# A change to a kernel

A Trainium2 kernel in raw Bass. Each change is traced through the code before it is run; then its result is given, and at the end why.

## The inputs

From the reference program:

~~~python
D_MODEL = 2048
BATCH = 1
SEQ = 512
DEPTH = 1
CTX_LEN = 256
GRID_W = 64
N_DIR = 2
D_MIX = D_MODEL
SSD_WIDTH = D_MIX // 2
GDN_WIDTH = D_MIX - SSD_WIDTH
SSD_HEAD_DIM = 64
SSD_HEADS = SSD_WIDTH // SSD_HEAD_DIM
SSD_GROUPS = 2
SSD_HEADS_PER_GROUP = SSD_HEADS // SSD_GROUPS
SSD_STATE = 128
SSD_CONV_DIM = SSD_WIDTH + 2 * SSD_GROUPS * SSD_STATE
GDN_HEAD_DIM = 128
GDN_HEADS = GDN_WIDTH // GDN_HEAD_DIM
GDN_CONV_DIM = 3 * GDN_WIDTH
CONV_K = 5
CHUNK = 128
EPS = 1e-6
OFF_XBC = D_MIX
OFF_DT = OFF_XBC + SSD_CONV_DIM
OFF_QKV = OFF_DT + N_DIR * SSD_HEADS
OFF_BETA = OFF_QKV + GDN_CONV_DIM
OFF_ALPHA = OFF_BETA + N_DIR * GDN_HEADS
IN_DIM = OFF_ALPHA + N_DIR * GDN_HEADS
DEPTH_2 = 2
N_MEM = 256
W_MEM = D_MODEL // 4
W_CONV = (D_MODEL - W_MEM) // 2
W_DIFF = D_MODEL - W_MEM - W_CONV
W_MIX = W_CONV + W_DIFF + W_MEM
CONV_GROUP_DIM = 128
CONV_GROUPS = W_CONV // CONV_GROUP_DIM
CONV_WIDTH = 3
DIFF_V_DIM = 128
DIFF_HALF_DIM = 64
MEM_HEAD_DIM = 128
def setup_inputs(seed=0):
    out = dict(first_inputs(seed))
    for name, value in second_inputs(seed + 1).items():
        if name != "x":
            out[name + "_2"] = value
    return out
def setup_inputs(seed=0):
    import zlib
    import numpy as np
    out = dict(_drawn_inputs(seed))
    spreads = {}
    factors = {'c_ctx': 3.634,
     'b_ada': 3.205,
     'conv_ssd_b': 5.177,
     'ssd_d': 3.224,
     'ssd_norm_w': 2.763,
     'gdn_norm_w': 4.775,
     'conv_b_2': 6.095,
     'diff_q_norm_g_2': 7.679,
     'diff_k_norm_g_2': 8.0,
     'lambda_k2_2': 5.373,
     'diff_head_norm_g_2': 7.5,
     'mem_norm_g_2': 8.0,
     'mem_q_norm_g_2': 8.0,
     'mem_k_norm_g_2': 8.0}
    for name, (base, spread) in spreads.items():
        noise = np.random.default_rng([zlib.crc32(name.encode()), seed]).standard_normal(out[name].shape)
        drawn = base * np.exp(spread * noise) if base else spread * noise
        out[name] = jnp.asarray(drawn.astype(out[name].dtype))
    for name, factor in factors.items():
        out[name] = (out[name] * factor).astype(out[name].dtype)
    return out
~~~

## The kernel

This version passes the check below. Parts that the changes do not touch are left out, as marked.

~~~python
import numpy as np
import concourse.bass as bass
from concourse import mybir
from contextlib import ExitStack
F32 = mybir.dt.float32
F32R = mybir.dt.float32r
BF16 = mybir.dt.bfloat16
ACT = mybir.ActivationFunctionType
ALU = mybir.AluOpType
AX = mybir.AxisListType
P = 128
D = 2048
KT = D // P
LAT, CTX = 512, 256
TOK = LAT + CTX
EPS = 1e-6
GRID = 64
TAPS = 5
SSD_W, SSD_H, SSD_P, SSD_N, SSD_G = 1024, 16, 64, 128, 2
GDN_W, GDN_H = 1024, 8
XBC = SSD_W + 2 * SSD_G * SSD_N
# ... lines 22 to 26 left out
LCH, CCH = LAT // P, CTX // P
# ... lines 28 to 31 left out
LAYERS = 2
W_CONV, W_DIFF, W_MEM = 768, 768, 512
IN2 = 4 * W_CONV + 4 * W_DIFF + 2 * W_MEM
MEMTOK = 256
DH, MH = W_DIFF // P, W_MEM // P
# ... lines 37 to 39 left out
C_ID, C_ONES, C_HALF, C_CUM, C_NEG, C_STRICT, C_LEVEL = 0, 128, 256, 384, 640, 896, 1152
# ... lines 41 to 67 left out
ROWS = [
# ... lines 69 to 74 left out
COL = {}
# ... lines 76 to 78 left out
        COL[_name] = _t * P + _at
        _at += _n
NMOD = 3 * KT
COL["mod"] = len(ROWS) * P
NCOL = COL["mod"] + 2 * NMOD
class Phase:
    def __init__(self, nc, name):
        self.nc, self.name, self.ctx, self.sems = nc, name, ExitStack(), []
    def __enter__(self):
        self.ctx.__enter__()
        return self
    def __exit__(self, *a):
        if self.sems:
            self.nc.clear_and_free_semaphores(self.sems)
            self.nc.all_engine_barrier()
        return self.ctx.__exit__(*a)
    def sb(self, name, shape, dt=F32):
        return self.ctx.enter_context(self.nc.sbuf_tensor(f"{self.name}_{name}", shape, dt))
    def pb(self, name, n=512):
        return self.ctx.enter_context(self.nc.psum_tensor(f"{self.name}_{name}", [P, n], F32))
    def sem(self, name):
        self.sems.append(self.nc.alloc_semaphore(f"{self.name}_{name}"))
        return self.sems[-1]
def bc(ap, n, at):
    v = ap.unsqueeze(at)
# ... lines 104 to 136 stand in the diff
            "gdn_norm_w": dr.gdn_norm_w, "diff_head_norm_g_2": dr.diff_head_norm_g_2,
            "mem_q_norm_g_2": dr.mem_q_norm_g_2, "mem_k_norm_g_2": dr.mem_k_norm_g_2,
            "conv_ssd_w": dr.conv_ssd_w.rearrange("a t (k p) -> (a t k) p", p=P),
            "conv_gdn_w": dr.conv_gdn_w.rearrange("a t (k p) -> (a t k) p", p=P),
            "conv_w_2": dr.conv_w_2.rearrange("a t (k p) -> (a t k) p", p=P),
        }
        for n, v in (("b_ada", dr.b_ada), ("pre_norm_w", dr.pre_norm_w), ("post_norm_w", dr.post_norm_w), ("norm_g_2", dr.norm_g_2),
                     ("mem_norm_g_2", dr.mem_norm_g_2), ("ssd_norm_w", dr.ssd_norm_w),
# ... lines 145 to 176 stand in the diff
                                pool.dma_start(rowt[at:at + n, t, half * 64:half * 64 + 64], src).then_inc(rows_loaded, 16)
# ... lines 178 to 237 stand in the diff
                act.wait_ge(c_loaded, 64)
# ... lines 239 to 257 stand in the diff
            def _(dve):
# ... lines 259 to 309 stand in the diff
        self.stage = ph.sb("stage", [P, deep, uk, 256])
        self.whi = ph.sb("whi", [P, slots, uk, 256], F32R)
        self.wlo = ph.sb("wlo", [P, slots, uk, 256], F32R)
        self.w_loaded = [ph.sem(f"w_loaded{j}") for j in range(deep)]
        self.hi_ready, self.lo_ready = ph.sem("hi_ready"), ph.sem("lo_ready")
        self.unit_done, self.bank_free = ph.sem("unit_done"), ph.sem("bank_free")
        self.lat = [[ph.pb(f"lat{s}{m}") for m in range(2)] for s in range(2)] if banks else None
        self.ctx = [ph.pb(f"ctx{s}") for s in range(2)] if banks and ctx else None
    def load(self, sp, b, pieces, first=False):
        for j in range(self.U):
            if not first or j >= self.deep:
                sp.wait_ge(self.lo_ready, b * self.U + (j - self.deep + 1))
            for at, src in pieces:
                n = src.shape[2]
                sp.dma_start(self.stage[:, j % self.deep, :, at:at + n], src[:, j * self.UK:(j + 1) * self.UK, :])\
                    .then_inc(self.w_loaded[j % self.deep], 16)
    def split_hi(self, act, b, loaded, n=256, first=False, pieces=1, units=None):
        for j in units or range(self.U):
            act.wait_ge(self.w_loaded[j % self.deep], loaded + j // self.deep * (16 * pieces))
            if not first or j >= self.slots:
                act.wait_ge(self.unit_done, b * self.U + (j - self.slots + 1))
            act.activation(self.whi[:, j % self.slots, :, 0:n], self.stage[:, j % self.deep, :, 0:n], ACT.Copy).then_inc(self.hi_ready, 1)
    def split_lo(self, dve, b, n=256, units=None):
        for j in units or range(self.U):
            dve.wait_ge(self.hi_ready, b * self.U + (j + 1))
            dve.tensor_tensor(self.wlo[:, j % self.slots, :, 0:n], self.stage[:, j % self.deep, :, 0:n],
                              self.whi[:, j % self.slots, :, 0:n].bitcast(F32), ALU.subtract).then_inc(self.lo_ready, 1)
    def products(self, pe, b, s, u_hi, u_lo, tiles=2, lat=True, ctx=True, u_ready=None):
        pe.wait_ge(self.bank_free, b + 1)
        for j in range(self.U):
            pe.wait_ge(self.lo_ready, b * self.U + (j + 1))
            for k in range(self.UK):
                kt = j * self.UK + k
                if u_ready is not None:
                    pe.wait_ge(u_ready, kt + 1)
# ... lines 345 to 353 left out
            mm.then_inc(self.unit_done, 1)
class Norm:
    def __init__(self, ph, src, T, outs, x, cols, modulated=False, rs=None):
        self.src, self.T, self.outs, self.x, self.cols, self.modulated, self.given = src, T, outs, x, cols, modulated, rs is not None
# ... lines 358 to 362 left out
        self.banks = [(0, LAT if T > LAT else T)] + ([(LAT, CTX)] if T > LAT else [])
        self.pss = None if self.given else [ph.pb(f"pss{i}") for i in range(len(self.banks))]
        self.ones_loaded, self.x_loaded = ph.sem("ones_loaded"), [ph.sem(f"x_loaded{g}") for g in range(4)]
        self.sq_ready, self.sq_used, self.var_ready = ph.sem("sq_ready"), ph.sem("sq_used"), ph.sem("var_ready")
        self.root_ready, self.scaled, self.moved = ph.sem("root_ready"), ph.sem("scaled"), ph.sem("moved")
        self.round_ready, self.scale_ready, self.u_ready = ph.sem("round_ready"), ph.sem("scale_ready"), ph.sem("u_ready")
    def load(self, sp, dr):
        if not self.given:
            sp.dma_start(self.ones[:], dr.consts[:, C_ONES:C_ONES + P]).then_inc(self.ones_loaded, 16)
        for g in range(4 if self.src is not None else 0):
            x_v = self.src.rearrange("(k p) t -> p k t", p=P)
            sp.dma_start(self.x[:, 4 * g:4 * g + 4, :], x_v[:, 4 * g:4 * g + 4, 0:self.T]).then_inc(self.x_loaded[g], 16)
# ... lines 375 to 412 left out
        for _, _, segs in self.outs:
# ... lines 414 to 450 left out
def project(nc, dr, cols, x_sb, rs):
    w_v = dr.w_in.rearrange("a (k p) n -> p (a k) n", p=P)
    GT = 3 * GDN_W // P
    SEGS = [
# ... lines 455 to 459 left out
    with Phase(nc, "proj") as ph:
        u_hi, u_lo = ph.sb("u_hi", [P, KT, TOK], F32R), ph.sb("u_lo", [P, KT, TOK], F32R)
        st = Stream(ph, uk=KT // 4)
        mod = COL["mod"]
        norm = Norm(ph, None, TOK, [(u_hi, u_lo, [(0, LAT, cols[:, mod + KT:mod + 2 * KT], cols[:, mod:mod + KT]),
                                                   (LAT, CTX, cols[:, mod + 4 * KT:mod + 5 * KT], cols[:, mod + 3 * KT:mod + 4 * KT])])],
                    x_sb, cols, modulated=True, rs=rs)
        obuf = ph.sb("obuf", [P, 2, TOK])
        zeroed, center, taps_done = ph.sem("zeroed"), ph.sem("center"), ph.sem("taps_done")
        out_ready, stored = [ph.sem(f"out_ready{m}") for m in range(2)], [ph.sem(f"stored{m}") for m in range(2)]
# ... lines 470 to 473 left out
        with nc.Block() as block:
# ... lines 475 to 483 left out
            def _(pool):
# ... lines 485 to 487 left out
                for n, (nb, _, ctx, _, _, _, out) in enumerate(SEGS):
                    T = TOK if ctx else LAT
# ... lines 490 to 504 left out
            def _(act):
# ... lines 506 to 508 left out
                def epilogue(n, i, c, following=True):
                    nb, _, ctx, wcol, step, bcol, _ = SEGS[n]
                    b, s = i * 2 + (BASE[n] + c), (BASE[n] + c) % 2
                    T = TOK if ctx else LAT
# ... lines 513 to 554 left out
            def _(dve):
                def taps(n, i, c):
                    nb, _, ctx, wcol, step, bcol, _ = SEGS[n]
# ... lines 558 to 614 left out
        zeroed, c_loaded, raw_loaded = ph.sem("zeroed"), ph.sem("c_loaded"), ph.sem("raw_loaded")
        d_done, a_done, p_done, stored = ph.sem("d_done"), ph.sem("a_done"), ph.sem("p_done"), ph.sem("stored")
# ... lines 617 to 720 left out
def ssd(nc, dr, cols, tq, ident):
    XT, NT = SSD_W // P, XBC // P
# ... lines 723 to 725 left out
        xT = ph.sb("xT", [P, NT, TOK])
# ... lines 727 to 732 left out
        ones = ph.sb("ones", [P, P])
# ... lines 734 to 737 left out
        zT, sq = ph.sb("zT", [P, XT, LAT]), ph.sb("sq", [P, 2, LAT])
        rs = ph.sb("rs", [P, SSD_G, LAT])
        tb = [ph.pb(f"tb{i}") for i in range(4)]
        pb = [ph.pb(f"pb{i}") for i in range(4)]
        loaded, c_loaded, z_loaded = [ph.sem(f"loaded{g}") for g in range(3)], ph.sem("c_loaded"), ph.sem("z_loaded")
        turned, taken_d, taken_a = ph.sem("turned"), ph.sem("taken_d"), ph.sem("taken_a")
# ... lines 744 to 748 left out
        out_turned, gated, squared, summed = ph.sem("out_turned"), ph.sem("gated"), ph.sem("squared"), ph.sem("summed")
        var_ready, root_ready, out_ready, stored = ph.sem("var_ready"), ph.sem("root_ready"), ph.sem("out_ready"), ph.sem("stored")
# ... lines 751 to 968 left out
def gdn(nc, dr, cols, tq, ident):
# ... lines 970 to 972 left out
    with Phase(nc, "gdn") as ph:
        qT, kT, vT = ph.sb("qT", [P, HG, LAT]), ph.sb("kT", [P, HG, TOK]), ph.sb("vT", [P, HG, TOK])
        zT = ph.sb("zT", [P, HG, LAT])
# ... lines 976 to 981 left out
        ones = ph.sb("ones", [P, P])
        idb = ph.sb("idb", [P, HG, P], BF16)
        AT, T, Q = (ph.sb(n, [P, 2, GW]) for n in ("AT", "T", "Q"))
# ... lines 985 to 995 left out
        c_loaded, idb_ready, eps_ready = ph.sem("c_loaded"), ph.sem("idb_ready"), ph.sem("eps_ready")
        squared, summed, logged, inverted, unit = (ph.sem(n) for n in ("squared", "summed", "logged", "inverted", "unit"))
# ... lines 998 to 1004 left out
        osq_ready, var_ready, std_ready, o_normed = (ph.sem(n) for n in ("osq_ready", "var_ready", "std_ready", "o_normed"))
        o_turned, out_ready, stored = ph.sem("o_turned"), ph.sem("out_ready"), ph.sem("stored")
        NT = 2 * HG
# ... lines 1008 to 1030 left out
                def load(i):
                    for dst, src, sem in ((qT, dr.qT, q_loaded), (kT, dr.kvT, k_loaded)):
                        sp.dma_start(dst[:], src[bass.ds(i * GW, GW), :].rearrange("(k p) t -> p k t", p=P)).then_inc(sem, 16)
                    for d in range(2):
                        sp.dma_start(E[:, d].rearrange("p h c q -> p (h c q)"),
                                     dr.arow[bass.ds(i * HG + (ALPHA0 + d * GDN_H), HG), :].rearrange("a t -> (a t)").partition_broadcast(P))\
                            .then_inc(e_loaded[d], 16)
                    sp.dma_start(vT[:], dr.kvT[bass.ds(i * GW + GDN_W, GW), :].rearrange("(k p) t -> p k t", p=P)).then_inc(v_loaded, 16)
# ... lines 1039 to 1357 left out
def project_plain(nc, dr, name, src, T, parts, pairs, cols, x=None, rs=None):
    with Phase(nc, name) as ph:
        st = Stream(ph, ctx=T < LAT)
# ... lines 1361 to 1363 left out
        obuf = ph.sb("obuf", [P, 2, 2, T])
        out_ready, stored = ph.sem("out_ready"), [ph.sem(f"stored{c}") for c in range(2)]
# ... lines 1366 to 1442 left out
    NB = D // 256
    with Phase(nc, name) as ph:
        st = Stream(ph, ctx=False)
# ... lines 1446 to 1449 left out
        rs, ones, gate = ph.sb("rs", [P, LAT]), ph.sb("ones", [P, P]), ph.sb("gate", [P, KT])
        pss = ph.pb("pss")
        y_loaded, x_loaded, c_loaded = [ph.sem(f"y_loaded{g}") for g in range(4)], ph.sem("x_loaded"), ph.sem("c_loaded")
        y_hi_ready, y_ready, zero_ready = ph.sem("y_hi_ready"), ph.sem("y_ready"), ph.sem("zero_ready")
        moved, squared, summed = ph.sem("moved"), ph.sem("squared"), ph.sem("summed")
        var_ready, std_ready, rs_ready, scaled = ph.sem("var_ready"), ph.sem("std_ready"), ph.sem("rs_ready"), ph.sem("scaled")
        added, stored = ph.sem("added"), ph.sem("stored")
        x_squared, x_summed, x_var_ready, x_root_ready = (ph.sem(n) for n in ("x_squared", "x_summed", "x_var_ready", "x_root_ready"))
# ... lines 1458 to 1613 left out
        turned, taken_d, taken_a, stored = (ph.sem(n) for n in ("turned", "taken_d", "taken_a", "stored"))
# ... lines 1615 to 1644 left out
def mix(nc, dr, l, cols, ident):
# ... lines 1646 to 1651 left out
    CT = W_CONV // P
    MT = MEMTOK // P
    with Phase(nc, f"mix{l}") as ph:
# ... lines 1655 to 1658 left out
        half, ones = ph.sb("half", [P, P]), ph.sb("ones", [P, P])
# ... lines 1660 to 1669 left out
        osq, var, gain = ph.sb("osq", [P, DH, LAT]), ph.sb("var", [P, DH * LCH]), ph.sb("gain", [P, 1])
# ... lines 1671 to 1673 left out
        sb, tb, ob, nb = ([ph.pb(f"{n}{j}") for j in range(2)] for n in ("sb", "tb", "ob", "nb"))
        c_loaded, m_loaded, v_loaded = (ph.sem(n) for n in ("c_loaded", "m_loaded", "v_loaded"))
# ... lines 1676 to 1681 left out
        squared = [ph.sem(f"squared{j}") for j in range(2)]
        turned, taken_d, taken_a = (ph.sem(n) for n in ("turned", "taken_d", "taken_a"))
        lam_sum, lam_exp, passed = ph.sem("lam_sum"), ph.sem("lam_exp"), ph.sem("passed")
# ... lines 1685 to 1687 left out
        osq_ready, var_ready, std_ready, inv_ready, o_ready = (
            ph.sem(n) for n in ("osq_ready", "var_ready", "std_ready", "inv_ready", "o_ready"))
        gate_loaded, o_turned, out_ready, stored = (ph.sem(n) for n in ("gate_loaded", "o_turned", "out_ready", "stored"))
# ... lines 1691 to 1707 left out
        with nc.Block() as block:
# ... lines 1709 to 1871 left out
            def _(act):
# ... lines 1873 to 1900 left out
                def exps(i, s, blocks):
# ... lines 1902 to 1904 left out
                    for b in blocks:
                        act.activation(sc[:, 4 * c + b, :], sc[:, 4 * c + b, :], ACT.Exp, bias=nmx[:, 4 * c + b:4 * c + b + 1],
                                       accum_out=sums[:, bass.ds(i * 16 + (4 * s + b), 1)]).then_inc(exp_done, 1)
# ... lines 1908 to 1928 left out
                with act.Fori(0, MH // 2) as i:
                    for j in range(2):
                        for g in range(2):
                            act.wait_ge(mtr, i * 4 + (2 * j + g + 1))
                            act.wait_ge(mmax, i * 4 + (2 * j + g + 1))
                            for b in range(2):
                                op = act.activation(sc[:, 2 * g + b, 0:MEMTOK], sb[g][:, b * MEMTOK:(b + 1) * MEMTOK], ACT.Exp,
                                                    bias=nmx[:, 2 * g + b:2 * g + b + 1],
                                                    accum_out=sums[:, bass.ds(i * 8 + (8 * DH + 4 * j + 2 * g + b), 1)])
                            op.then_inc(mexp, 1)
            @block.vector
            def _(dve):
# ... lines 1941 to 1950 left out
                for k in range(CT):
# ... lines 1952 to 1959 left out
                    b0 = COL["conv_b_2"] + l * CT + k
# ... lines 1961 to 1985 left out
                def maxima(i, s, first=False):
# ... lines 1987 to 1994 left out
                    for b in range(LCH):
                        dve.wait_ge(score_done, i * 16 + (4 * s + b + 1))
                        dve.sem_inc(passed, 1)
                        dve.tensor_tensor_reduce(out=sc[:, 4 * c + b, :], in0=sb[b % 2][:],
                                                 in1=alibi[:, j, (LCH - 1 - b) * P:(LCH - 1 - b) * P + LAT],
                                                 scale=1.0, scalar=-3.0e38, op0=ALU.add, op1=ALU.max,
                                                 accum_out=mx[:, 4 * c + b:4 * c + b + 1]).then_inc(read_done, 1)
# ... lines 2002 to 2042 left out
                dve.sem_inc(mpt, 2)
# ... lines 2044 to 2054 left out
                def mem_head(i, j, following):
# ... lines 2056 to 2067 left out
                    dve.tensor_tensor(blocks(at), blocks(ob[0][:]), bc(rc[:, 0:4], P, 2), ALU.mult).then_inc(mcomb, 1)
# ... lines 2069 to 2074 left out
                dve.tensor_scalar(var[:], var[:], 1.0 / P, EPS, ALU.mult, ALU.add).then_inc(var_ready, 1)
                dve.wait_ge(std_ready, 1)
                dve.reciprocal(var[:], var[:]).then_inc(inv_ready, 1)
                with dve.Fori(0, MH // 2 - 1) as i:
# ... lines 2079 to 2082 left out
                dve.wait_ge(gate_loaded, 32)
                for n in range(DH + MH):
                    dve.wait_ge(o_turned, n + 1)
                    if n < DH:
                        op = dve.scalar_tensor_tensor(out=inv[:, n, :], in0=nb[n % 2][:], scalar=gain[:], in1=inv[:, n, :],
                                                      op0=ALU.mult, op1=ALU.mult)
                    else:
                        op = dve.tensor_tensor(inv[:, n, :], nb[n % 2][:], inv[:, n, :], ALU.mult)
                    op.then_inc(out_ready, 1)
INPUTS = ["x", "c", "ctx", "c_ctx", "w_ada", "b_ada", "pre_norm_w", "post_norm_w", "w_in", "conv_ssd_w", "conv_ssd_b",
          "conv_gdn_w", "ssd_a_log", "ssd_dt_bias", "ssd_d", "ssd_norm_w", "gdn_a_log", "gdn_dt_bias", "gdn_norm_w",
# ... lines 2094 to 2116 stand in the diff
            ssd(nc, dr, cols, tq, ident)
            gdn(nc, dr, cols, tq, ident)
        C = W_CONV
        for l in range(LAYERS + 1):
            with Phase(nc, f"x{l}") as ph:
                x, x_rs = ph.sb("x", [P, KT, LAT]), ph.sb("x_rs", [P, LAT])
                if l == 0:
                    project_out(nc, dr, "out0", dr.w_out.rearrange("a (k p) n -> p (a k) n", p=P), dr.xT, dr.x1T, cols, True, x, x_rs)
                else:
                    last = l == LAYERS
                    project_out(nc, dr, f"outl{l}", dr.w_out_2[l - 1].rearrange("(k p) n -> p k n", p=P), dr.x1T if l == 1 else dr.x2T,
                                None if last else dr.x2T, cols, False, x, x_rs)
                    if last:
                        finish(nc, dr, x, ident)
                        break
                g0 = COL["norm_g_2"] + l * KT
                project_plain(nc, dr, f"pl{l}", None, LAT,
                              [(dr.w_in_2[l].rearrange("(k p) n -> p k n", p=P), cols[:, g0:g0 + KT], dr.pT)],
# ... lines 2135 to 2143 left out
    arrays, dr = {}, {}
# ... lines 2145 to 2147 left out
        dr[name] = nc.dram_tensor(f"in_{name}_dram", a.shape, mybir.dt.from_np(a.dtype), kind="ExternalInput").ap()
# ... lines 2149 to 2151 left out
        dr[name] = nc.dram_tensor(f"{name}_dram", a.shape, F32, kind="ExternalInput").ap()
    for name, shape in SCRATCH.items():
        dr[name] = nc.dram_tensor(f"scr_{name}", shape, F32, kind="Internal").ap()
# ... lines 2155 to 2157 left out
~~~

## The check

Each version is built for the chip and then run in the instruction-level simulator with its race detector on. The run must end, and the outputs must be finite and agree with the reference within bounds. A version can fail by a data race, a semaphore race, a deadlock, NaN or inf, wrong values, a read of memory that it has not written, or a refusal by the build. The simulator fills memory that was never written with NaN and refuses most reads of bytes that still belong to an earlier tile.

## Change 1, to the kernel above

~~~diff
--- before.py
+++ after.py
@@ -104,33 +104,59 @@
     shape = list(v.shape)
     shape[at] = n
     return v.to_broadcast(shape)
-def modulate(nc, dr, cols, ident, x_sb, rs):
-    BT = 3
-    NB = 3 * D // 256
-    tiles = [(dr.mem, t) for t in range(MEMTOK // P)] + [(dr.x, t) for t in range(LCH)] + [(dr.ctx, t) for t in range(CCH)]
-    assert BT * len(tiles) == NB
+def front(nc, dr, cols, ident, x_sb, rs):
+    UK, UN, DEEP, SLOTS = 2, KT // 2, 6, 4
+    NB, NK, LEAD = 3 * D // 512, LAYERS * 2 * W_MEM // 512, 4
     MTL = MEMTOK // P
-    with Phase(nc, "ada") as ph:
-        st = Stream(ph, banks=False, uk=KT // 4, deep=4, slots=4)
-        crow = ph.sb("crow", [2 * KT, P])
-        cact = ph.sb("cact", [2 * KT, P])
-        c_hi, c_lo, zero = ph.sb("c_hi", [P, KT, P], F32R), ph.sb("c_lo", [P, KT, P], F32R), ph.sb("zero", [P, P])
-        rows = ph.sb("rows", [2, 2, 256])
+    NTL = LCH + CCH
+    seq = [("a", b, u) for b in range(LEAD) for u in range(UN)]
+    for r in range(NK):
+        for u in range(UN):
+            seq += [("a", LEAD + 2 * r + v // UN, v % UN) for v in (2 * u, 2 * u + 1)] + [("k", r, u)]
+    NU = len(seq)
+    assert NB == LEAD + 2 * NK
+    def on_pool(i):
+        return i >= LEAD * UN and i % 3 == 0
+    def lo_count(i):
+        return sum(on_pool(j) == on_pool(i) for j in range(i + 1))
+    last_of = {(kind, b): i for i, (kind, b, u) in enumerate(seq) if u == UN - 1}
+    MEM_AT, X_AT, X_STEP = 14, 26, 4
+    mem_at = {MEM_AT + q: q for q in range(4 * MTL)}
+    x_at = {X_AT + X_STEP * q: q for q in range(4 * NTL)}
+    tiles = [(dr.x, t) for t in range(LCH)] + [(dr.ctx, t) for t in range(CCH)]
+    x_load_at = {MEM_AT + 10: 0, MEM_AT + 16: 1} | {X_AT + 4 * X_STEP * t - 12: t for t in range(2, NTL)}
+    rows_at = {last_of["a", b] + 6: b for b in range(NB) if last_of["a", b] + 6 < NU}
+    take_at = {last_of["a", b] + 3: b for b in range(NB) if last_of["a", b] + 3 < NU}
+    kv_at = {last_of["k", r] + 3: r for r in range(NK) if last_of["k", r] + 3 < NU}
+    with Phase(nc, "front") as ph:
+        stage = ph.sb("stage", [P, DEEP, UK, 512])
+        whi, wlo = ph.sb("whi", [P, SLOTS, UK, 512], F32R), ph.sb("wlo", [P, SLOTS, UK, 512], F32R)
+        crow, cact = ph.sb("crow", [2 * KT, P]), ph.sb("cact", [2 * KT, P])
+        c4, zero = ph.sb("c4", [P, KT, P], F32R), ph.sb("zero", [P, P])
+        rows = ph.sb("rows", [4, 2, 512])
         rowt = ph.sb("rowt", [P, len(ROWS), P])
         xin = ph.sb("xin", [P, 2, D])
-        mem = ph.sb("mem", [P, KT, MEMTOK])
-        acc, pst, turned = [ph.pb(f"acc{j}") for j in range(2)], [ph.pb(f"pst{g}") for g in range(4)], [ph.pb(f"turned{j}") for j in range(2)]
+        square = ph.sb("square", [P, D], BF16)
+        u_hi, u_lo = ph.sb("u_hi", [P, KT, MEMTOK], F32R), ph.sb("u_lo", [P, KT, MEMTOK], F32R)
+        obuf = ph.sb("obuf", [P, 2, 512])
+        mroot, root = ph.sb("mroot", [P, MTL]), ph.sb("root", [P, NTL])
+        diag, ones = ph.sb("diag", [P, NTL, P]), ph.sb("ones", [P, P])
         modc = ph.sb("modc", [P, 2 * NMOD])
-        NTL = len(tiles)
-        square, root = ph.sb("square", [P, D]), ph.sb("root", [P, NTL])
-        diag, ones = ph.sb("diag", [P, NTL, P]), ph.sb("ones", [P, P])
-        squared, var_ready, root_ready, diag_ready, rs_done = (ph.sem(n) for n in ("squared", "var_ready", "root_ready", "diag_ready", "rs_done"))
-        c_loaded, rows_loaded, x_loaded = ph.sem("c_loaded"), ph.sem("rows_loaded"), [ph.sem(f"x_loaded{j}") for j in range(2)]
-        act_done, c_turned, c_rounded, c_ready = ph.sem("act_done"), ph.sem("c_turned"), ph.sem("c_rounded"), ph.sem("c_ready")
-        rows_turned, c_zeroed = ph.sem("rows_turned"), ph.sem("c_zeroed")
-        row_ready, mod_turned, passed = ph.sem("row_ready"), ph.sem("mod_turned"), ph.sem("passed")
-        x_turned, taken, stored = ph.sem("x_turned"), ph.sem("taken"), ph.sem("stored")
-        w_v = dr.w_ada.rearrange("a (k p) n -> p (a k) n", p=P)
+        acc, pst, kvb = ([ph.pb(f"{n}{j}") for j in range(2)] for n in ("acc", "pst", "kvb"))
+        turned, misc = ph.pb("turned"), ph.pb("misc")
+        w_loaded = [ph.sem(f"w_loaded{j}") for j in range(DEEP)]
+        hi_ready, lo_d, lo_p, unit_done = (ph.sem(n) for n in ("hi_ready", "lo_d", "lo_p", "unit_done"))
+        c_loaded, rows_loaded, xin_loaded = ph.sem("c_loaded"), ph.sem("rows_loaded"), [ph.sem(f"xin_loaded{j}") for j in range(2)]
+        act_done, c_turned, c_zeroed, c_rounded, c_ready = (ph.sem(n) for n in ("act_done", "c_turned", "c_zeroed", "c_rounded", "c_ready"))
+        rows_turned, cols_ready = ph.sem("rows_turned"), ph.sem("cols_ready")
+        m_squared, m_var, m_root, m_scaled = (ph.sem(n) for n in ("m_squared", "m_var", "m_root", "m_scaled"))
+        m_turned, m_hi, m_lo = ph.sem("m_turned"), ph.sem("m_hi"), ph.sem("m_lo")
+        x_turned, x_taken, x_squared = ph.sem("x_turned"), ph.sem("x_taken"), ph.sem("x_squared")
+        var_ready, root_ready, diag_ready, rs_done = (ph.sem(n) for n in ("var_ready", "root_ready", "diag_ready", "rs_done"))
+        row_ready, mod_turned = ph.sem("row_ready"), ph.sem("mod_turned")
+        kv_taken, kv_stored, x_stored = ph.sem("kv_taken"), [ph.sem(f"kv_stored{j}") for j in range(2)], ph.sem("x_stored")
+        w_ada = dr.w_ada.rearrange("a (k p) n -> p (a k) n", p=P)
+        w_kv = [dr.w_mem_kv_2[l].rearrange("(k p) n -> p k n", p=P) for l in range(LAYERS)]
         NR = len(ROWS)
         height = [sum(n for _, n in rows) for rows in ROWS]
         views = {
@@ -145,32 +171,39 @@
                      ("conv_ssd_b", dr.conv_ssd_b), ("conv_b_2", dr.conv_b_2)):
             views[n] = v.rearrange("a (k p) -> (a k) p", p=P)
         ndma = sum(len(r) for r in ROWS) + 2
-        def in_turns(eng, body):
-            for n in range(MTL):
-                body(BT * n, n % 2, n, mem[:, :, n * P:(n + 1) * P])
-            with eng.Fori(0, (len(tiles) - MTL) // 2) as i:
-                for j in range(2):
-                    body(i * (2 * BT) + BT * (MTL + j), j, i * 2 + (MTL + j), x_sb[:, :, bass.ds(i * (2 * P) + j * P, P)])
+        def gain(r, kt):
+            at = COL["mem_norm_g_2"] + r // 2 * KT + kt
+            return cols[:, at:at + 1]
         with nc.Block() as block:
             @block.sync
             def _(sp):
                 sp.dma_start(ident[:], dr.consts[:, C_ID:C_ID + P]).then_inc(c_loaded, 16)
-                sp.dma_start(ones[:], dr.consts[:, C_ONES:C_ONES + P]).then_inc(c_loaded, 16)
                 sp.dma_start(crow[0:KT, :], dr.c.rearrange("a (k p) -> (a k) p", p=P)).then_inc(c_loaded, 16)
                 sp.dma_start(crow[KT:2 * KT, :], dr.c_ctx.rearrange("(k p) -> k p", p=P)).then_inc(c_loaded, 16)
-                st.load(sp, 0, [(0, w_v[:, :, 0:256])], first=True)
-                with sp.Fori(1, NB) as b:
-                    st.load(sp, b, [(0, w_v[:, :, bass.ds(b * 256, 256)])])
+                sp.dma_start(ones[:], dr.consts[:, C_ONES:C_ONES + P]).then_inc(c_loaded, 16)
+                for i, (kind, b, u) in enumerate(seq):
+                    if i >= DEEP:
+                        sp.wait_ge(lo_p if on_pool(i - DEEP) else lo_d, lo_count(i - DEEP))
+                    src = w_ada[:, 2 * u:2 * u + 2, b * 512:(b + 1) * 512] if kind == "a" else \
+                        w_kv[b // 2][:, 2 * u:2 * u + 2, b % 2 * 512:(b % 2 + 1) * 512]
+                    sp.dma_start(stage[:, i % DEEP, :, :], src).then_inc(w_loaded[i % DEEP], 16)
+                    if i == 3:
+                        for n in range(MTL):
+                            sp.dma_start(xin[:, n, :], dr.mem[0, n * P:(n + 1) * P, :]).then_inc(xin_loaded[n], 16)
+                    if i in x_load_at:
+                        t = x_load_at[i]
+                        if t < 2:
+                            sp.wait_ge(m_turned, 4 * t + 4)
+                        else:
+                            sp.wait_ge(x_turned, 4 * (t - 1))
+                            sp.wait_ge(x_squared, t - 1)
+                        src, row = tiles[t]
+                        sp.dma_start(xin[:, t % 2, :], src[0, row * P:(row + 1) * P, :]).then_inc(xin_loaded[t % 2], 16)
             @block.gpsimd
             def _(pool):
-                def load(n):
-                    src, t = tiles[n]
-                    pool.dma_start(xin[:, n % 2, :], src[0, t * P:(t + 1) * P, :]).then_inc(x_loaded[n % 2], 16)
-                load(0)
-                load(1)
-                for t, rows in enumerate(ROWS):
+                for t, rows_t in enumerate(ROWS):
                     at = 0
-                    for name, n in rows:
+                    for name, n in rows_t:
                         if name in ("diff_q_norm_g_2", "diff_k_norm_g_2"):
                             src = dr.diff_q_norm_g_2 if name == "diff_q_norm_g_2" else dr.diff_k_norm_g_2
                             for half in range(2):
@@ -178,60 +211,94 @@
                         else:
                             pool.dma_start(rowt[at:at + n, t, :], views[name]).then_inc(rows_loaded, 16)
                         at += n
-                for n in range(2, len(tiles)):
-                    pool.wait_ge(x_turned, 4 * (n - 1))
-                    pool.wait_ge(squared, n - 1)
-                    load(n)
-                    if n == MTL + 1:
-                        pool.wait_ge(taken, 4 * MTL)
-                        pool.dma_start(dr.memT.rearrange("(k p) t -> p k t", p=P), mem[:]).then_inc(stored, 16)
-                pool.wait_ge(taken, 4 * (MTL + LCH))
-                pool.dma_start(dr.xT.rearrange("(k p) t -> p k t", p=P), x_sb[:, :, 0:LAT]).then_inc(stored, 16)
-                pool.wait_ge(stored, 32)
+                def store_kv(r):
+                    for j in range(2):
+                        pool.wait_ge(kv_taken, 2 * r + j + 1)
+                        row = r % 2 * 512 + j * 256
+                        pool.dma_start(dr.mkvT[r // 2][row:row + 256, :].rearrange("(m p) t -> p m t", p=P),
+                                       obuf[:, j, :].rearrange("p (m t) -> p m t", m=2)).then_inc(kv_stored[j], 16)
+                for i, (kind, b, u) in enumerate(seq):
+                    if on_pool(i):
+                        pool.wait_ge(hi_ready, i + 1)
+                        pool.tensor_tensor(wlo[:, i % SLOTS, :, :], stage[:, i % DEEP, :, :], whi[:, i % SLOTS, :, :].bitcast(F32), ALU.subtract)                            .then_inc(lo_p, 1)
+                    if kind == "k" and u == 2 and b >= 1:
+                        store_kv(b - 1)
+                    if i == X_AT + 4 * X_STEP * LCH + 4:
+                        pool.wait_ge(x_taken, 4 * LCH)
+                        pool.dma_start(dr.xT.rearrange("(k p) t -> p k t", p=P), x_sb[:, :, 0:LAT]).then_inc(x_stored, 16)
+                store_kv(NK - 1)
+                pool.wait_ge(x_stored, 16)
+                for j in range(2):
+                    pool.wait_ge(kv_stored[j], 16 * NK)
             @block.tensor
             def _(pe):
                 pe.wait_ge(act_done, 1)
-                pe.transpose(pst[0][:, 0:2 * KT], cact[:], ident[0:2 * KT, 0:2 * KT]).then_inc(c_turned, 1)
+                pe.transpose(misc[:, 0:2 * KT], cact[:], ident[0:2 * KT, 0:2 * KT]).then_inc(c_turned, 1)
                 pe.wait_ge(c_ready, 1)
-                def turn_rows(b, s):
+                def turn_rows(b):
                     pe.wait_ge(row_ready, b + 1)
-                    pe.sem_inc(passed, 1)
-                    for m in range(2):
-                        mm = pe.transpose(turned[s][:, 2 * m:2 * m + 2], rows[:, s, m * P:(m + 1) * P], ident[0:2, 0:2])
+                    for m in range(4):
+                        at = (4 * b + m) * 4
+                        mm = pe.transpose(turned[:, at:at + 4], rows[:, b % 2, m * P:(m + 1) * P], ident[0:4, 0:4])
                     mm.then_inc(mod_turned, 1)
-                def body(b0, j, n, dst):
-                    pe.wait_ge(x_loaded[j], (n - j) * 8 + 16)
-                    for g in range(4):
-                        if type(n) is not int or n:
-                            pe.wait_ge(taken, n * 4 + g - 3)
+                for i, (kind, b, u) in enumerate(seq):
+                    if kind == "a":
+                        if u == 0 and b >= 2:
+                            pe.wait_ge(row_ready, b - 1)
+                        pe.wait_ge(lo_p if on_pool(i) else lo_d, lo_count(i))
+                        for k in range(UK):
+                            for n, w in enumerate((whi, wlo)):
+                                mm = pe.matmul(acc[b % 2][:], c4[:, 2 * u + k, :], w[:, i % SLOTS, k, :],
+                                               start=(u == k == n == 0), stop=(u == UN - 1 and k == UK - 1 and n == 1))
+                    else:
+                        if u == 0:
+                            if b == 0:
+                                pe.wait_ge(m_lo, 4 * MTL)
+                            else:
+                                pe.wait_ge(kv_taken, 2 * b)
+                        pe.wait_ge(lo_d, lo_count(i))
+                        for k in range(UK):
+                            kt = 2 * u + k
+                            for m in range(4):
+                                for n, (w, ut) in enumerate(((whi, u_hi), (whi, u_lo), (wlo, u_hi))):
+                                    mm = pe.matmul(kvb[m // 2][:, m % 2 * 256:(m % 2 + 1) * 256], w[:, i % SLOTS, k, m * P:(m + 1) * P], ut[:, kt, :],
+                                                   start=(kt == n == 0 and m % 2 == 0), stop=(kt == KT - 1 and n == 2), skip_group_check=True)
+                    mm.then_inc(unit_done, 1)
+                    if i in rows_at:
+                        turn_rows(rows_at[i])
+                    if i == 4:
+                        pe.wait_ge(rows_loaded, 16 * ndma)
+                        for t in range(NR):
+                            mm = pe.transpose(misc[:, t * P:t * P + height[t]], rowt[0:height[t], t, :], ident[0:height[t], 0:height[t]])
+                        mm.then_inc(rows_turned, 1)
+                    if i in mem_at:
+                        q = mem_at[i]
+                        n, g = q // 4, q % 4
+                        pe.wait_ge(m_scaled, n + 1)
+                        if q >= 2:
+                            pe.wait_ge(m_lo, q - 1)
                         for k in range(4):
-                            mm = pe.transpose(pst[g][:, k * P:(k + 1) * P], xin[:, j, (4 * g + k) * P:(4 * g + k + 1) * P], ident[:])
+                            mm = pe.transpose(pst[q % 2][:, k * P:(k + 1) * P], xin[:, n, (4 * g + k) * P:(4 * g + k + 1) * P], ident[:])
+                        mm.then_inc(m_turned, 1)
+                    if i in x_at:
+                        q = x_at[i]
+                        t, g = q // 4, q % 4
+                        if q == 0:
+                            pe.wait_ge(m_lo, 4 * MTL)
+                        if g == 0:
+                            pe.wait_ge(xin_loaded[t % 2], 16 * (t // 2 + 2))
+                        if q >= 2:
+                            pe.wait_ge(x_taken, q - 1)
+                        for k in range(4):
+                            mm = pe.transpose(pst[q % 2][:, k * P:(k + 1) * P], xin[:, t % 2, (4 * g + k) * P:(4 * g + k + 1) * P], ident[:])
                         mm.then_inc(x_turned, 1)
-                    for q in range(BT):
-                        b, s = b0 + q, (j + q) % 2
-                        if type(b) is not int or b >= 2:
-                            pe.wait_ge(row_ready, b - 1)
-                        for u in range(st.U):
-                            pe.wait_ge(st.lo_ready, b * st.U + (u + 1))
-                            for k in range(st.UK):
-                                kt = u * st.UK + k
-                                for p, (wt, ct) in enumerate(((st.whi, c_hi), (st.whi, c_lo), (st.wlo, c_hi))):
-                                    mm = pe.matmul(acc[s][:, 0:256], ct[:, kt, :], wt[:, u, k, :], start=(kt == p == 0),
-                                                   stop=(kt == KT - 1 and p == 2))
-                            mm.then_inc(st.unit_done, 1)
-                        if type(b) is not int or b >= 1:
-                            turn_rows(b - 1, 1 - s)
-                in_turns(pe, body)
-                pe.wait_ge(rows_loaded, 16 * ndma)
-                pe.wait_ge(taken, 4 * NTL)
-                for t in range(NR):
-                    mm = pe.transpose(pst[1][:, t * P:t * P + height[t]], rowt[0:height[t], t, :],
-                                      ident[0:height[t], 0:height[t]])
-                mm.then_inc(rows_turned, 1)
-                turn_rows(NB - 1, 1)
+                for b in range(NB):
+                    if b not in rows_at.values():
+                        turn_rows(b)
                 pe.wait_ge(diag_ready, 1)
-                for n in range(2):
-                    mm = pe.matmul(pst[2 + n][:], ones[:], diag[:, 4 * n:4 * n + 4, :].rearrange("p n t -> p (n t)"), start=True, stop=True)
+                pe.wait_ge(x_taken, 4 * NTL)
+                for n, w in enumerate((LCH, CCH)):
+                    mm = pe.matmul(pst[n][:, 0:w * P], ones[:], diag[:, 4 * n:4 * n + w, :].rearrange("p n t -> p (n t)"), start=True, stop=True)
                 mm.then_inc(rs_done, 1)
             @block.scalar
             def _(act):
@@ -239,19 +306,41 @@
                 act.activation(cact[:], crow[:], ACT.Silu).then_inc(act_done, 1)
                 act.wait_ge(c_turned, 1)
                 act.wait_ge(c_zeroed, 1)
-                act.activation(c_hi[:, :, 0:2].rearrange("p k v -> p v k"), pst[0][:, 0:2 * KT].rearrange("p (v k) -> p v k", v=2), ACT.Copy)\
+                act.activation(c4[:, :, 0:2].rearrange("p k v -> p v k"), misc[:, 0:2 * KT].rearrange("p (v k) -> p v k", v=2), ACT.Copy)\
                     .then_inc(c_rounded, 1)
-                def body(b0, j, n, dst):
-                    for q in range(BT):
-                        first = q == 0 and type(b0) is int and b0 == 0
-                        st.split_hi(act, b0 + q, (b0 + (q + 1)) * 16, first=first)
-                        if q == 0:
-                            for g in range(4):
-                                act.wait_ge(x_turned, n * 4 + (g + 1))
-                                act.activation(dst[:, 4 * g:4 * g + 4, :], pst[g][:].rearrange("p (k t) -> p k t", k=4), ACT.Copy)\
-                                    .then_inc(taken, 1)
-                            act.activation(square[:], xin[:, j, :], ACT.Square, accum_out=root[:, bass.ds(n, 1)]).then_inc(squared, 1)
-                in_turns(act, body)
+                for i, (kind, b, u) in enumerate(seq):
+                    act.wait_ge(w_loaded[i % DEEP], 16 * (i // DEEP + 1))
+                    if i >= SLOTS:
+                        act.wait_ge(unit_done, i - SLOTS + 1)
+                    if kind == "a":
+                        act.activation(whi[:, i % SLOTS, :, :], stage[:, i % DEEP, :, :], ACT.Copy).then_inc(hi_ready, 1)
+                    else:
+                        if b == u == 0:
+                            act.wait_ge(cols_ready, 1)
+                        for k in range(UK):
+                            op = act.activation(whi[:, i % SLOTS, k, :], stage[:, i % DEEP, k, :], ACT.Copy, scale=gain(b, 2 * u + k))
+                        op.then_inc(hi_ready, 1)
+                    if i == 5:
+                        for n in range(MTL):
+                            act.wait_ge(xin_loaded[n], 16)
+                            if n:
+                                act.wait_ge(m_squared, n)
+                            act.activation(square[:], xin[:, n, :], ACT.Square, accum_out=mroot[:, n:n + 1]).then_inc(m_squared, 1)
+                    if i == 7:
+                        act.wait_ge(m_var, 1)
+                        act.activation(mroot[:], mroot[:], ACT.Sqrt).then_inc(m_root, 1)
+                    if i in mem_at:
+                        q = mem_at[i]
+                        n, g = q // 4, q % 4
+                        act.wait_ge(m_turned, q + 1)
+                        act.activation(u_hi[:, 4 * g:4 * g + 4, n * P:(n + 1) * P], pst[q % 2][:].rearrange("p (k t) -> p k t", k=4), ACT.Copy)\
+                            .then_inc(m_hi, 1)
+                    if i - 2 in x_at and x_at[i - 2] % 4 == 0:
+                        t = x_at[i - 2] // 4
+                        act.wait_ge(xin_loaded[t % 2], 16 * (t // 2 + 2))
+                        if t:
+                            act.wait_ge(x_squared, t)
+                        act.activation(square[:], xin[:, t % 2, :], ACT.Square, accum_out=root[:, t:t + 1]).then_inc(x_squared, 1)
                 act.wait_ge(var_ready, 1)
                 act.activation(root[:], root[:], ACT.Sqrt).then_inc(root_ready, 1)
             @block.vector
@@ -259,51 +348,89 @@
                 dve.memset(zero[:], 0.0)
                 dve.memset(cols[:], 0.0)
                 dve.drain()
-                dve.tensor_copy(c_hi[:], bc(zero[:], KT, 1))
-                dve.tensor_copy(c_lo[:], bc(zero[:], KT, 1))
+                dve.tensor_copy(c4[:], bc(zero[:], KT, 1))
                 dve.drain().then_inc(c_zeroed, 1)
                 dve.wait_ge(c_rounded, 1)
-                dve.tensor_tensor(c_lo[:, :, 0:2].rearrange("p k v -> p v k"), pst[0][:, 0:2 * KT].rearrange("p (v k) -> p v k", v=2),
-                                  c_hi[:, :, 0:2].rearrange("p k v -> p v k").bitcast(F32), ALU.subtract).then_inc(c_ready, 1)
-                def collect(b, s):
-                    dve.wait_ge(mod_turned, b + 1)
-                    dve.tensor_copy(modc[:, bass.ds(b * 4, 4)], turned[s][:, 0:4])
-                def take(b, s):
-                    dve.wait_ge(st.unit_done, b * st.U + st.U)
-                    if type(b) is not int or b >= 2:
-                        collect(b - 2, s)
-                    dve.tensor_copy(rows[:, s, :], acc[s][0:2, 0:256]).then_inc(row_ready, 1)
-                st.split_lo(dve, 0)
-                st.split_lo(dve, 1)
-                take(0, 0)
-                st.split_lo(dve, 2)
-                take(1, 1)
-                st.split_lo(dve, 3)
-                take(2, 0)
-                with dve.Fori(2, NB // 2) as i:
-                    for s in range(2):
-                        st.split_lo(dve, i * 2 + s)
-                        take(i * 2 + (s - 1), 1 - s)
-                take(NB - 1, 1)
-                dve.wait_ge(squared, NTL)
+                dve.tensor_tensor(c4[:, :, 2:4].rearrange("p k v -> p v k"), misc[:, 0:2 * KT].rearrange("p (v k) -> p v k", v=2),
+                                  c4[:, :, 0:2].rearrange("p k v -> p v k").bitcast(F32), ALU.subtract).then_inc(c_ready, 1)
+                def take(b):
+                    dve.wait_ge(unit_done, last_of["a", b] + 1)
+                    if b >= 2:
+                        dve.wait_ge(mod_turned, b - 1)
+                    dve.tensor_copy(rows[:, b % 2, :], acc[b % 2][0:4, :]).then_inc(row_ready, 1)
+                def take_kv(r):
+                    dve.wait_ge(unit_done, last_of["k", r] + 1)
+                    for j in range(2):
+                        if r:
+                            dve.wait_ge(kv_stored[j], 16 * r)
+                        dve.tensor_copy(obuf[:, j, :], kvb[j][:]).then_inc(kv_taken, 1)
+                for i, (kind, b, u) in enumerate(seq):
+                    if kind == "k":
+                        dve.wait_ge(hi_ready, i + 1)
+                        for k in range(UK):
+                            op = dve.scalar_tensor_tensor(out=wlo[:, i % SLOTS, k, :], in0=stage[:, i % DEEP, k, :], scalar=gain(b, 2 * u + k),
+                                                          in1=whi[:, i % SLOTS, k, :].bitcast(F32), op0=ALU.mult, op1=ALU.subtract)
+                        op.then_inc(lo_d, 1)
+                    elif not on_pool(i):
+                        dve.wait_ge(hi_ready, i + 1)
+                        dve.tensor_tensor(wlo[:, i % SLOTS, :, :], stage[:, i % DEEP, :, :], whi[:, i % SLOTS, :, :].bitcast(F32), ALU.subtract)\
+                            .then_inc(lo_d, 1)
+                    if i == 6:
+                        dve.wait_ge(rows_turned, 1)
+                        for t in range(NR):
+                            dve.tensor_copy(cols[:, t * P:t * P + height[t]], misc[:, t * P:t * P + height[t]])
+                        dve.drain().then_inc(cols_ready, 1)
+                        dve.wait_ge(m_squared, MTL)
+                        dve.tensor_scalar(mroot[:], mroot[:], 1.0 / D, EPS, ALU.mult, ALU.add).then_inc(m_var, 1)
+                    if i == 9:
+                        dve.wait_ge(m_root, 1)
+                        dve.reciprocal(mroot[:], mroot[:])
+                        dve.drain()
+                        for n in range(MTL):
+                            dve.tensor_scalar(xin[:, n, :], xin[:, n, :], mroot[:, n:n + 1], None, ALU.mult).then_inc(m_scaled, 1)
+                    if i in mem_at:
+                        q = mem_at[i]
+                        n, g = q // 4, q % 4
+                        dve.wait_ge(m_hi, q + 1)
+                        at = (slice(None), slice(4 * g, 4 * g + 4), slice(n * P, (n + 1) * P))
+                        dve.tensor_tensor(u_lo[at], pst[q % 2][:].rearrange("p (k t) -> p k t", k=4), u_hi[at].bitcast(F32), ALU.subtract)\
+                            .then_inc(m_lo, 1)
+                    if i - 1 in x_at:
+                        q = x_at[i - 1]
+                        t, g = q // 4, q % 4
+                        dve.wait_ge(x_turned, q + 1)
+                        dve.tensor_copy(x_sb[:, 4 * g:4 * g + 4, t * P:(t + 1) * P], pst[q % 2][:].rearrange("p (k t) -> p k t", k=4))\
+                            .then_inc(x_taken, 1)
+                    if i in take_at:
+                        take(take_at[i])
+                    if i in kv_at:
+                        take_kv(kv_at[i])
+                dve.wait_ge(x_squared, NTL)
                 dve.tensor_scalar(root[:], root[:], 1.0 / D, EPS, ALU.mult, ALU.add).then_inc(var_ready, 1)
-                dve.wait_ge(rows_turned, 1)
-                for t in range(NR):
-                    dve.tensor_copy(cols[:, t * P:t * P + height[t]], pst[1][:, t * P:t * P + height[t]])
-                for s in range(2):
-                    collect(NB - 2 + s, s)
+                for b in range(NB):
+                    if b not in take_at.values():
+                        take(b)
                 dve.wait_ge(root_ready, 1)
                 dve.reciprocal(root[:], root[:])
                 dve.drain()
                 for n in range(NTL):
                     dve.tensor_scalar(diag[:, n, :], ident[:], root[:, n:n + 1], None, ALU.mult)
                 dve.drain().then_inc(diag_ready, 1)
+                for r in range(NK):
+                    if r not in kv_at.values():
+                        take_kv(r)
+                dve.wait_ge(mod_turned, NB)
+                parts = turned[:, 0:4 * NMOD].rearrange("p (n h v) -> p h v n", h=2, v=2)
+                dve.tensor_copy(modc[:].rearrange("p (v n) -> p v n", v=2), parts[:, 0, :, :])
+                dve.drain()
                 b0, m0 = COL["b_ada"], COL["mod"]
+                dve.tensor_tensor(modc[:].rearrange("p (v n) -> p v n", v=2), modc[:].rearrange("p (v n) -> p v n", v=2), parts[:, 1, :, :], ALU.add)
+                dve.drain()
                 dve.tensor_tensor(cols[:, m0:m0 + 2 * NMOD].rearrange("p (v n) -> p v n", v=2),
-                                  modc[:].rearrange("p (n v) -> p v n", v=2), bc(cols[:, b0:b0 + NMOD], 2, 1), ALU.add)
+                                  modc[:].rearrange("p (v n) -> p v n", v=2), bc(cols[:, b0:b0 + NMOD], 2, 1), ALU.add)
                 dve.wait_ge(rs_done, 1)
-                for n in range(2):
-                    dve.tensor_copy(rs[:, 512 * n:512 * n + 512], pst[2 + n][:])
+                for n, w in enumerate((LAT, CTX)):
+                    dve.tensor_copy(rs[:, LAT * n:LAT * n + w], pst[n][:, 0:w])
 class Stream:
     def __init__(self, ph, ctx=True, banks=True, uk=KT // 2, deep=2, slots=2):
         self.UK, self.U, self.deep, self.slots = uk, KT // uk, deep, slots
@@ -2094,23 +2221,18 @@
           "w_out", "mem_2", "norm_g_2", "w_in_2", "conv_w_2", "conv_b_2", "diff_q_norm_g_2", "diff_k_norm_g_2",
           "lambda_q1_2", "lambda_k1_2", "lambda_q2_2", "lambda_k2_2", "diff_head_norm_g_2", "mem_norm_g_2",
           "w_mem_kv_2", "mem_q_norm_g_2", "mem_k_norm_g_2", "w_out_2"]
-SCRATCH = {"xT": (D, LAT), "memT": (D, MEMTOK), "zT": (D, LAT), "xbcT": (XBC, TOK),
+SCRATCH = {"xT": (D, LAT), "zT": (D, LAT), "xbcT": (XBC, TOK),
            "qT": (GDN_W, LAT), "kvT": (2 * GDN_W, TOK), "smallT": (NSMALL, TOK), "arow": (NSMALL, TOK), "yT": (D, LAT), "x1T": (D, LAT), "x2T": (D, LAT), "pT": (IN2, LAT),
            "mkvT": (LAYERS, 2 * W_MEM, MEMTOK)}
 def program(nc, dr):
     with Phase(nc, "all") as whole:
         cols = whole.sb("cols", [P, NCOL])
         ident = whole.sb("ident", [P, P])
-        rs = whole.sb("rs", [P, MEMTOK + TOK])
+        rs = whole.sb("rs", [P, TOK])
         with Phase(nc, "tokens") as ph:
             x_sb = ph.sb("x_sb", [P, KT, TOK])
-            modulate(nc, dr, cols, ident, x_sb, rs)
-            project(nc, dr, cols, x_sb, rs[:, MEMTOK:])
-        m0 = COL["mem_norm_g_2"]
-        project_plain(nc, dr, "kv", dr.memT, MEMTOK,
-                      [(dr.w_mem_kv_2[l].rearrange("(k p) n -> p k n", p=P), cols[:, m0 + l * KT:m0 + (l + 1) * KT], dr.mkvT[l])
-                       for l in range(LAYERS)],
-                      [(l, 2, 0, W_MEM, ACT.Copy, ACT.Copy) for l in range(LAYERS)], cols, rs=rs[:, 0:MEMTOK])
+            front(nc, dr, cols, ident, x_sb, rs)
+            project(nc, dr, cols, x_sb, rs)
         with Phase(nc, "mixers") as ph:
             tq = ph.sb("tq", [P, NQ, NCH, NSMALL])
             decays(nc, dr, tq, ident)
~~~

### Trace

1. Hunks in order.
- `modulate` becomes `front`: an unrolled `seq`, new `stage`/`whi`/`wlo`/`c4`/`rows`/`u_hi`/`u_lo`/`obuf`, PSUM `acc`×2, `pst`×2, `kvb`×2, `turned`, `misc`, and new semaphores.
- Sync: weight loads over `DEEP` = 6 slots, and `xin` loads.
- Pool: row loads, a share of the low parts, stores of `mkvT` and `xT`.
- PE: modulation products, key/value products, transposes of memory and x.
- Scalar and Vector: splits, squares, takes, the final sums.
- `SCRATCH` loses `memT`; `rs` shrinks to `[P, TOK]`; the "kv" `project_plain` call goes.

2. Constants. `NB` = 6144/512 = 12, `NK` = 4, and the assert 12 = 4 + 8 holds. `seq` has 32 "a" units, then 32 triples (a, a, k): `NU` = 128. `on_pool` is true at 33, 36, ..., always the second "a" of a triple; k units sit at 34, 37, .... So Vector's unconditional k branch and PE's `lo_d` wait for k agree with `lo_count`. `last_of` for "a" is 7, 15, 23, 31, 42, 54, 66, ..., 126; for "k" it is 55, 79, 103, 127.

3. Space. Eight one-bank PSUM tensors fill all eight banks exactly. SBUF: stage 24576, whi and wlo 32768, c4 8192, rows 4096, xin 16384, square 4096, u_hi and u_lo 32768, obuf 4096, and about 11.5 KB of small ones come to about 135 KB. With `x_sb` 49152 and the outer ~6 KB the total is near 190 KB, against about 208 KiB usable. `rowt` and `misc` keep the old layout of `NR` slices in one 512-column bank.

4. Is a weight slot overwritten early? SP at i waits for the low part of i-6; that low part waited `hi_ready`, so both readers of `stage` are finished. Scalar at i waits `unit_done` i-3, so unit i-4 has left `whi`; the `wlo` writer follows through `hi_ready, i + 1`, whichever engine it is. PE waits `lo_p` or `lo_d` by the same predicate. The slot ring is closed for both writers.

5. Modulation arithmetic. `c4` columns 0:2 are the rounded values, 2:4 the remainders, the rest zero. PE waits `c_ready`, which follows `c_rounded`, which follows `c_zeroed`. Each of `whi`, `wlo` multiplies all four, so `acc[b % 2][0:4]` holds high and low rows. `start=(u == k == n == 0)` is true once per b. Transposes put `rows` at `(4*b+m)*4`, maximum 192 columns of `turned`; the view `(n h v)` reads h = high/low and v = c/c_ctx, matching row order. The two halves are added with drains between, then `b_ada` is added.

6. Reuse of `acc` and `rows`. b = 2 starts at i=16 after `row_ready` 1, given by `take(0)` at Vector's i=10. b = 6 starts at 56 after `row_ready` 5, from `take(4)` at 45. `take(b)` waits `mod_turned` b-1, meaning row block b-2 is turned; for b = 5 (Vector 57) that block was turned at PE 37. Last: `take(11)` after the loop needs `mod_turned` 10, given at PE 108, and PE then turns b = 11. No cycle appears.

7. `misc` is used twice. Its first content is read by Scalar, then Vector, before `c_ready`; PE overwrites it at i=4, after that wait. Vector copies at 6 following `rows_turned`, drains, and increments `cols_ready`. Scalar waits that before the first k unit at 34, so the gains are written before use.

8. Memory path. SP issues both `xin` loads after i=3. Scalar squares at 5, Vector scales the sum after `m_squared` 2, Scalar roots at 7, Vector takes reciprocals and scales `xin` at 9. PE turns at 14..21 under `m_scaled`, and from q=2 waits `m_lo, q - 1`, freeing the bank. Vector waits `m_hi`, so Scalar and Vector never read one `pst` bank together. At i=14 each engine does its unit work before the transpose work, so Scalar waiting `m_turned` 1 depends only on unit 14, already split. The bf16 `square` is a discarded output; `mroot` and `root` are fp32, and the Trainium skill's activation-table page says the accumulator sums fp32 results.

9. x path. t=0 and 1 load after `m_turned` 4 and 8 (PE 17 and 21, loads placed at 24 and 30). Does an early increment satisfy the later wait? Readers wait `16 * (t // 2 + 2)`: 32 for t=0, 48 for t=2, and each reload is issued only after its predecessor was consumed. t=2 loads at SP 46 after `x_turned` 4 (PE 38) and `x_squared` 1 (Scalar 28); t=5 at SP 94 needs `x_turned` 16 (PE 86) and is used at PE 106. Banks: q≥2 waits `x_taken, q - 1`; q=0 waits all eight `m_lo`. The first x square overwrites `square` after the memory squares were waited through `m_var`.

10. Key/value PSUM. Each `kvb` bank holds two 256-column groups. `start` is set only for m even at kt=0, n=0; the odd half's first matmul finds its bits cleared. The PSUM page of the Trainium skill gives exactly this as a working idiom: start only on the first matmul in the bank, disjoint columns. PE unit 58 (r=1) waits `kv_taken` 2; Vector at 58 writes its low part, then waits `unit_done` 56, unit 55 being finished already, and takes. No circular wait.

11. `obuf`: `take_kv(1)` at Vector 82 waits `kv_stored` 16, whose store is at Pool 64 after `kv_taken`. `take_kv(3)` after the loop needs 48, from Pool 112. Row `r % 2 * 512 + j * 256` with `m=2` matches banks m//2 and the weight columns. The scaled weight w·gain is split consistently: Scalar rounds it, `scalar_tensor_tensor` forms the remainder.

12. Pool operands: `stage`, `whi`, `wlo` are all SBUF, so no PSUM rule is met. Pool waits `hi_ready` for every item. The `xT` store at i=94 waits `x_taken` 16, reached at Vector 87. Final waits cover `x_stored` and both `kv_stored`.

13. Tail. The sum into `pst` waits `diag_ready` and `x_taken` 24. `ones` is the fourth load under Scalar's `c_loaded, 64`, which orders PE transitively. `rs` columns are 0:512 and 512:768, as the new `project` call expects. `rs` passes as a tensor, not a slice; the lines in `Norm` that store it are left out.

14. No unordered pair, cyclic wait or unwritten read was found. The riskiest access is the `kvb` half without `start`, closed by `m % 2 == 0` and by PE's `kv_taken, 2 * b` wait; next is Pool sharing `wlo`, closed by `hi_ready` after `unit_done`. The forecast is a pass, with residual doubt about builder checks on the new Pool f32r output.

Verdict before the run: it passes the check (chance of passing: 82 in 100).

### Result

The version passed the check. It also gave the right result on a Trainium2 chip.

## Why change 1 passed

A near version was refused by the build:

~~~text
ValueError: I-347: Engine Pool is invalid for TensorScalarPtr instruction. Must be DVE. A scalar_tensor_tensor runs only on the Vector engine (DVE), and the compiler refuses the program. Use nc.vector.scalar_tensor_tensor
  line 2275, in kernel: program(nc, _types.SimpleNamespace(**dr))
  line 2231, in program: front(nc, dr, cols, ident, x_sb, rs)
  line 205, in front: @block.gpsimd
  line 228, in _: op = pool.scalar_tensor_tensor(out=wlo[:, i % SLOTS, k, :], in0=stage[:, i % DEEP, k, :], scalar=gain(b, 2 * u + k),
~~~

From that version to this one:

~~~diff
--- before.py
+++ after.py
@@ -116,8 +116,8 @@
     NU = len(seq)
     assert NB == LEAD + 2 * NK
-    def done_a(i):
-        return sum(kind == "a" for kind, _, _ in seq[:i + 1])
-    def done_k(i):
-        return sum(kind == "k" for kind, _, _ in seq[:i + 1])
+    def on_pool(i):
+        return i >= LEAD * UN and i % 3 == 0
+    def lo_count(i):
+        return sum(on_pool(j) == on_pool(i) for j in range(i + 1))
     last_of = {(kind, b): i for i, (kind, b, u) in enumerate(seq) if u == UN - 1}
     MEM_AT, X_AT, X_STEP = 14, 26, 4
@@ -146,5 +146,5 @@
         turned, misc = ph.pb("turned"), ph.pb("misc")
         w_loaded = [ph.sem(f"w_loaded{j}") for j in range(DEEP)]
-        hi_ready, lo_a, lo_k, unit_done = (ph.sem(n) for n in ("hi_ready", "lo_a", "lo_k", "unit_done"))
+        hi_ready, lo_d, lo_p, unit_done = (ph.sem(n) for n in ("hi_ready", "lo_d", "lo_p", "unit_done"))
         c_loaded, rows_loaded, xin_loaded = ph.sem("c_loaded"), ph.sem("rows_loaded"), [ph.sem(f"xin_loaded{j}") for j in range(2)]
         act_done, c_turned, c_zeroed, c_rounded, c_ready = (ph.sem(n) for n in ("act_done", "c_turned", "c_zeroed", "c_rounded", "c_ready"))
@@ -184,8 +184,5 @@
                 for i, (kind, b, u) in enumerate(seq):
                     if i >= DEEP:
-                        if seq[i - DEEP][0] == "a":
-                            sp.wait_ge(lo_a, done_a(i - DEEP))
-                        else:
-                            sp.wait_ge(lo_k, done_k(i - DEEP))
+                        sp.wait_ge(lo_p if on_pool(i - DEEP) else lo_d, lo_count(i - DEEP))
                     src = w_ada[:, 2 * u:2 * u + 2, b * 512:(b + 1) * 512] if kind == "a" else \
                         w_kv[b // 2][:, 2 * u:2 * u + 2, b % 2 * 512:(b % 2 + 1) * 512]
@@ -221,14 +218,10 @@
                         pool.dma_start(dr.mkvT[r // 2][row:row + 256, :].rearrange("(m p) t -> p m t", p=P),
                                        obuf[:, j, :].rearrange("p (m t) -> p m t", m=2)).then_inc(kv_stored[j], 16)
-                pool.wait_ge(cols_ready, 1)
                 for i, (kind, b, u) in enumerate(seq):
-                    if kind == "k":
+                    if on_pool(i):
                         pool.wait_ge(hi_ready, i + 1)
-                        for k in range(UK):
-                            op = pool.scalar_tensor_tensor(out=wlo[:, i % SLOTS, k, :], in0=stage[:, i % DEEP, k, :], scalar=gain(b, 2 * u + k),
-                                                           in1=whi[:, i % SLOTS, k, :].bitcast(F32), op0=ALU.mult, op1=ALU.subtract)
-                        op.then_inc(lo_k, 1)
-                        if u == 2 and b >= 1:
-                            store_kv(b - 1)
+                        pool.tensor_tensor(wlo[:, i % SLOTS, :, :], stage[:, i % DEEP, :, :], whi[:, i % SLOTS, :, :].bitcast(F32), ALU.subtract)                            .then_inc(lo_p, 1)
+                    if kind == "k" and u == 2 and b >= 1:
+                        store_kv(b - 1)
                     if i == X_AT + 4 * X_STEP * LCH + 4:
                         pool.wait_ge(x_taken, 4 * LCH)
@@ -253,5 +246,5 @@
                         if u == 0 and b >= 2:
                             pe.wait_ge(row_ready, b - 1)
-                        pe.wait_ge(lo_a, done_a(i))
+                        pe.wait_ge(lo_p if on_pool(i) else lo_d, lo_count(i))
                         for k in range(UK):
                             for n, w in enumerate((whi, wlo)):
@@ -264,5 +257,5 @@
                             else:
                                 pe.wait_ge(kv_taken, 2 * b)
-                        pe.wait_ge(lo_k, done_k(i))
+                        pe.wait_ge(lo_d, lo_count(i))
                         for k in range(UK):
                             kt = 2 * u + k
@@ -331,4 +324,6 @@
                         for n in range(MTL):
                             act.wait_ge(xin_loaded[n], 16)
+                            if n:
+                                act.wait_ge(m_squared, n)
                             act.activation(square[:], xin[:, n, :], ACT.Square, accum_out=mroot[:, n:n + 1]).then_inc(m_squared, 1)
                     if i == 7:
@@ -344,4 +339,6 @@
                         t = x_at[i - 2] // 4
                         act.wait_ge(xin_loaded[t % 2], 16 * (t // 2 + 2))
+                        if t:
+                            act.wait_ge(x_squared, t)
                         act.activation(square[:], xin[:, t % 2, :], ACT.Square, accum_out=root[:, t:t + 1]).then_inc(x_squared, 1)
                 act.wait_ge(var_ready, 1)
@@ -369,8 +366,14 @@
                         dve.tensor_copy(obuf[:, j, :], kvb[j][:]).then_inc(kv_taken, 1)
                 for i, (kind, b, u) in enumerate(seq):
-                    if kind == "a":
+                    if kind == "k":
+                        dve.wait_ge(hi_ready, i + 1)
+                        for k in range(UK):
+                            op = dve.scalar_tensor_tensor(out=wlo[:, i % SLOTS, k, :], in0=stage[:, i % DEEP, k, :], scalar=gain(b, 2 * u + k),
+                                                          in1=whi[:, i % SLOTS, k, :].bitcast(F32), op0=ALU.mult, op1=ALU.subtract)
+                        op.then_inc(lo_d, 1)
+                    elif not on_pool(i):
                         dve.wait_ge(hi_ready, i + 1)
                         dve.tensor_tensor(wlo[:, i % SLOTS, :, :], stage[:, i % DEEP, :, :], whi[:, i % SLOTS, :, :].bitcast(F32), ALU.subtract)\
-                            .then_inc(lo_a, 1)
+                            .then_inc(lo_d, 1)
                     if i == 6:
                         dve.wait_ge(rows_turned, 1)
~~~

The riskiest place is who computes the low part of the key/value units. Each needs stage times a per-partition gain minus the rounded `whi`, a `scalar_tensor_tensor`. Here that call stands in the Vector block under `if kind == "k":`. Pool gets only modulation units: `on_pool` is true at 33, 36, ..., while key/value units sit at 34, 37, ..., so Pool issues only the plain `pool.tensor_tensor(wlo[...` on SBUF operands.

The near version gave Pool a `pool.scalar_tensor_tensor(...)` for every `kind == "k"`. The build stopped: "Engine Pool is invalid for TensorScalarPtr instruction. Must be DVE." The rule comes from the message; the GPSIMD page does not state it, though it describes a `TENSOR_TENSOR` add on that engine.

Moving the work also changes the counting. PE and sync choose with `lo_p if on_pool(...) else lo_d`, and `lo_count(i)` counts the units of the same engine, so each wait matches the increments of one in-order writer. Slot reuse holds by `act.wait_ge(unit_done, i - SLOTS + 1)` before `whi`, and by `hi_ready` before `wlo`.

The near version also lacked `m_squared` and `x_squared` waits between writes of `square`; the build refused it before any run, so their effect is not run.

The trace in hindsight. The forecast was right. Steps 2, 4 and 12 carry it: k units never fall to Pool, both `wlo` writers follow `hi_ready`, and Pool touches only SBUF. Step 12 tested memory, not whether Pool may run the instruction, which is what the near version broke.

Step 3, "about 11.5 KB of small ones", is false: `misc` has 512 columns, so at most four row tiles, and the small buffers come to at most 7584 bytes. The named ones are 126976, so at most 134560 in all; the total near 190 KB stands.

Step 8, "depends only on unit 14", is false: PE also waits `m_scaled, n + 1`, which Vector gives at i=9, earlier, so no cycle.

The result settles the doubt over Pool's f32r output. Step 13's `Norm` rests on left-out lines.

To carry over. When elementwise work is shared out to Pool, check that the exact instruction, not only its operands' memory, is allowed there: `scalar_tensor_tensor` is Vector only, while this fp32 `tensor_tensor` subtract built and ran. Then recount every semaphore that was split between the two writers.
